# A change to a kernel

A Trainium2 kernel in Tile for eight cores. Each change is traced through the code before it is run; then its result is given, and at the end why.

## The inputs

From the reference program:

~~~python
D_MODEL = 1024
BATCH = 1
SEQ = 256
DEPTH = 2
MEM_LEN = 256
CONV_WIDTH = 256
CONV_K = 3
RET_HEADS = 4
RET_QK_DIM = 64
RET_V_DIM = 128
RET_CHUNK = 128
RET_QK = RET_HEADS * RET_QK_DIM
RET_V = RET_HEADS * RET_V_DIM
ROPE_BASE = 10000.0
SG_GROUPS = 4
SG_GROUP_DIM = 64
SG_WIDTH = SG_GROUPS * SG_GROUP_DIM
SG_CHUNK = 128
N_BRANCH = 3
XA_HEADS = 4
XA_HEAD_DIM = D_MODEL // XA_HEADS
D_FF = -(-8 * D_MODEL // (3 * 256)) * 256
EPS = 1e-6
IN_WIDTHS = (CONV_WIDTH, CONV_WIDTH, CONV_WIDTH,
             RET_QK, RET_QK, RET_V, RET_V,
             2 * SG_WIDTH,
             N_BRANCH * D_MODEL)
IN_COLS = int(sum(IN_WIDTHS))
IN_SPLITS = [int(s) for s in np.cumsum(IN_WIDTHS)[:-1]]
kernel_name = "hybrid_conv_retention_sgu_xattn_block"
_drawn_inputs = setup_float32
def setup_float32(seed: int = 0) -> dict:
    key = jax.random.key(0)
    ks = jax.random.split(key, 32)
    L = DEPTH
    f32 = jnp.float32
    def w(k, shape, fan_in):
        return jax.random.normal(k, shape, f32) * (fan_in ** -0.5)
    def gain(k, shape):
        return 1.0 + 0.02 * jax.random.normal(k, shape, f32)
    return {
        "x": jax.random.normal(ks[0], (BATCH, SEQ, D_MODEL), f32),
        "mem": jax.random.normal(ks[1], (BATCH, MEM_LEN, D_MODEL), f32),
        "norm_mix": gain(ks[2], (L, D_MODEL)),
        "w_in": w(ks[3], (L, D_MODEL, IN_COLS), D_MODEL),
        "conv_w": 0.5 * jax.random.normal(ks[4], (L, CONV_K, CONV_WIDTH), f32),
        "w_a_out": w(ks[5], (L, CONV_WIDTH, D_MODEL), CONV_WIDTH),
        "ret_gn": gain(ks[6], (L, RET_V)),
        "w_b_out": w(ks[7], (L, RET_V, D_MODEL), RET_V),
        "sg_ln": gain(ks[8], (L, SG_WIDTH)),
        "sg_w": w(ks[9], (L, SG_GROUPS, SG_CHUNK, SG_CHUNK), SG_CHUNK),
        "sg_b": 1.0 + 0.1 * jax.random.normal(ks[10], (L, SG_GROUPS, SG_CHUNK), f32),
        "w_c_out": w(ks[11], (L, SG_WIDTH, D_MODEL), SG_WIDTH),
        "w_o": w(ks[12], (L, D_MODEL, D_MODEL), D_MODEL),
        "norm_xa": gain(ks[13], (L, D_MODEL)),
        "norm_mem": gain(ks[14], (L, D_MODEL)),
        "xa_q": w(ks[15], (L, D_MODEL, D_MODEL), D_MODEL),
        "xa_k": w(ks[16], (L, D_MODEL, D_MODEL), D_MODEL),
        "xa_v": w(ks[17], (L, D_MODEL, D_MODEL), D_MODEL),
        "xa_o": w(ks[18], (L, D_MODEL, D_MODEL), D_MODEL),
        "norm_ffn": gain(ks[19], (L, D_MODEL)),
        "w1": w(ks[20], (L, D_MODEL, D_FF), D_MODEL),
        "w3": w(ks[21], (L, D_MODEL, D_FF), D_MODEL),
        "w2": w(ks[22], (L, D_FF, D_MODEL), D_FF),
        "final_norm": gain(ks[23], (D_MODEL,)),
    }
def setup_float32(seed=0):
    import zlib
    import numpy as np
    out = dict(_drawn_inputs(seed))
    spreads = {}
    factors = {'ret_gn': 6.311,
     'sg_ln': 8.0,
     'norm_xa': 8.0,
     'norm_mem': 8.0,
     'norm_ffn': 3.065,
     'final_norm': 2.906}
    for name, (base, spread) in spreads.items():
        noise = np.random.default_rng([zlib.crc32(name.encode()), seed]).standard_normal(out[name].shape)
        drawn = base * np.exp(spread * noise) if base else spread * noise
        out[name] = __import__('jax').numpy.asarray(drawn.astype(out[name].dtype))
    for name, factor in factors.items():
        out[name] = (out[name] * factor).astype(out[name].dtype)
    return out
def setup_inputs():
    return {k: jnp.asarray(v).astype(jnp.bfloat16) for k, v in setup_float32(0).items()}
~~~

## The kernel

This version passes the check below. Parts that the changes do not touch are left out, as marked.

~~~python
import numpy as np
import concourse.bass as bass
from concourse import mybir
F32 = mybir.dt.float32
BF = mybir.dt.bfloat16
FP = mybir.dt.float16
ACT = mybir.ActivationFunctionType
ALU = mybir.AluOpType
AX = mybir.AxisListType
ET = mybir.EngineType
EPS = 1e-6
ALL = ("core_a", "core_b", "hbm")
# ... lines 13 to 55 left out
def kernel(tc, ins, outs):
    nc = tc.nc
    V, S, G, PE, Q = nc.vector, nc.scalar, nc.gpsimd, nc.tensor, nc.sync
# ... lines 59 to 65 left out
    with ExitStack() as es:
        wp = es.enter_context(tc.sbuf_pool(name="wp", bufs=1))
        xp = es.enter_context(tc.sbuf_pool(name="xp", bufs=1))
        tp = es.enter_context(tc.sbuf_pool(name="tp", bufs=1))
        cp = es.enter_context(tc.psum_pool(name="cp", bufs=1))
        def T(shape, dt, name, tag=None, bufs=1):
            return tp.tile(shape, dt, name=name, tag=tag or name, bufs=bufs)
        def W(shape, dt, name, tag=None):
            return wp.tile(shape, dt, name=name, tag=tag or name)
        cnt = [0]
        def BK(i, dt=F32):
            cnt[0] += 1
            return cp.tile([128, 512 if dt == F32 else 1024], dt, name=f"k{i}_{cnt[0]}", tag=f"b{i}")
# ... lines 79 to 90 left out
        X2, X3, X4, FFR = (xp.tile([128, 2, 8, 128], FP, name=nm) for nm in ("X2", "X3", "X4", "FFR"))
# ... lines 92 to 138 left out
        wA, wZ, wC, wG = {}, {}, {}, {}
        wa, wb, wc, wo_, wk, wq, wv, xo, w1, w3, w2 = ({} for _ in range(11))
# ... lines 141 to 143 left out
        def load_A(l):
            w = w_in(l)
            A = wA[l] = W([128, 8, 256], BF, f"wA{l}", "wA")
            for a in range(2):
                ks = slice(a * 4, a * 4 + 4)
# ... lines 149 to 151 left out
        def load_Z(l):
            w = w_in(l)
            Z = wZ[l] = W([128, 8, 448], BF, f"wZ{l}", "wZ")
            for a in range(2):
                ks = slice(a * 4, a * 4 + 4)
# ... lines 157 to 164 left out
        def load_gates(l):
            w = w_in(l)
            t = wG[l] = W([128, 8, 3, 128], BF, f"wG{l}", "wG")
            for i in range(3):
                for a in range(2):
                    ks = slice(a * 4, a * 4 + 4)
                    D(t[:, ks, i], w[:, ks, bass.ds(2816 + i * 1024 + pid_s * 128, 128)])
# ... lines 172 to 239 left out
        wz = W([128, 256], BF, "wz")
        G.memset(wz[:], 0.0)
        onef = W([128, 128], F32, "onef")
        oneb = W([128, 1], BF, "oneb")
        mhalf = W([128, 2], F32, "mhalf")
        zp = W([32, 258], FP, "zp")
        hdp = [W([128, 384], FP, f"hdp{c}") for c in range(2)]
        G.memset(onef[:], 1.0)
        G.memset(oneb[:], 1.0)
        G.memset(mhalf[:], -0.5)
        G.memset(zp[:], 0.0)
        for c in range(2):
            G.memset(hdp[c][:], 0.0)
        idf = W([128, 128], F32, "idf")
        idh = W([128, 128], FP, "idh")
# ... lines 255 to 257 left out
        def FB(dt=F32):
            fbank[0] = 13 - fbank[0]
            return BK(fbank[0], dt)
        def warm(n, w=256):
            if n:
                ps = FB()
                for _ in range(n):
                    PE.matmul(ps[:, 0:w], wz[:, 0:128], wz[:, 0:w], start=True, stop=True)
        warm(16)
        psg = BK(5, BF)
        PE.transpose(psg[:, 0:56], gvec[:], idb[0:56, 0:56])
        gT = W([128, 56], F32, "gT")
        V.tensor_copy(gT[:], psg[:, 0:56])
        V.tensor_scalar(gT[:, 16:32], gT[:, 16:32], 1.0 / 16.0, None, ALU.mult)
        gmT = W([128, 2, 8], F32, "gmT")
        def split_gain(dst, src):
            V.tensor_scalar(dst[:, 1], src, 2097153.0, None, ALU.mult)
            V.tensor_tensor(dst[:, 0], dst[:, 1], src, ALU.subtract)
            V.tensor_tensor(dst[:, 0], dst[:, 1], dst[:, 0], ALU.subtract)
            V.tensor_tensor(dst[:, 1], src, dst[:, 0], ALU.subtract)
        gxs = W([128, 2, 8], F32, "gxs")
# ... lines 279 to 284 stand in the diff
        def gfin(k): return gT[:, 48 + k:48 + k + 1]
        def small_prep(l):
            r = small_raw[l]
            f = W([32, 3], F32, f"cvf{l}")
            V.tensor_copy(f[:], r["cvw"][:])
            t = cvd[l] = W([32, 3, 32], FP, f"cvd{l}")
            for i in range(3):
                V.tensor_scalar(t[:, i], idf[0:32, 0:32], f[:, i:i + 1], None, ALU.mult)
            for dct, nm in ((gnt, "gn"), (sgb, "sgb")):
                dct[l] = W([128, 1], F32, f"{nm}f{l}")
                V.tensor_copy(dct[l][:], r[nm][:])
            ps = BK(7, BF)
            PE.transpose(ps[:, 0:128], r["sgw"][:], idb)
            t = sgw[l] = W([128, 128], F32, f"wsT{l}")
            V.tensor_tensor(t[:], ps[:, 0:128], trilT, ALU.mult)
        def rstd_of(out, src, n, scale, eps, l):
            t = T([128, 2], F32, f"rt_{out.name}", tag="rst_t", bufs=2)
            V.tensor_scalar(t[:, 0:n], src, scale, eps, ALU.mult, ALU.add)
            G.tensor_tensor(out[:, 0:n], t[:, 0:n], mhalf[:, 0:n], ALU.pow)
        with tc.collective(replica_groups=GROUPS, shared_outs=[t[:] for t in shared], sems=len(keys)) as cc:
# ... lines 305 to 311 left out
            def fill(n=1):
                for _ in range(min(n, len(fill_q))):
                    fill_q.pop(0)()
            mmT = {}
            tabs = {}
            def mem_sq(c):
                if c == 0:
                    tabs["mss"] = T([128, 2], F32, "mss")
                    tabs["mr"] = T([128, 2], F32, "mr")
                junk = T([128, 1024], BF, f"junkm{c}", tag="junkt")
                S.activation(junk[:], memn[:, c], ACT.Square, accum_out=tabs["mss"][:, c:c + 1])
                if c == 1:
                    rstd_of(tabs["mr"], tabs["mss"][:], 2, 1.0 / 1024, EPS, 0)
            def mem_spread():
                dm = T([128, 2, 128], F32, "dm", tag="dg")
                ps = FB()
                for c in range(2):
                    V.tensor_scalar(dm[:, c], idf[:], tabs["mr"][:, c:c + 1], None, ALU.mult)
                    PE.matmul(ps[:, c * 128:(c + 1) * 128], onef[:], dm[:, c], start=True, stop=True)
                Rm = tabs["Rm"] = W([128, 256], F32, "Rm")
                S.activation(Rm[:], ps[:, 0:256], ACT.Copy)
# ... lines 333 to 335 left out
            def mm_half(l, j):
                if j == 0:
                    mmT[l] = W([128, 2 - l, 8, 256], FP, f"mm{l}")
                ps = FB(BF)
# ... lines 340 to 344 left out
                tabs["mm", j] = pv
            def mm_evac(l, j):
                pv = tabs["mm", j]
                for k4 in range(4):
                    k = 4 * j + k4
                    for t in range(2 - l):
                        g = gmT[:, 1, k:k + 1] if l else gms[:, t, k:k + 1]
                        if j == 1:
                            S.activation(mmT[l][:, t, k], pv[:, k4], ACT.Copy, scale=g)
                        else:
                            V.tensor_scalar(mmT[l][:, t, k], pv[:, k4], g, None, ALU.mult)
            def t_K(l, db, half):
                n = 2 - l
                if db == 0 and half == 0:
                    tabs["kt", l] = T([128, 2, n, 256], FP, f"kt{l}", tag="kt")
                if half == 0:
                    tabs["kps"] = FB()
                ps = tabs["kps"]
                kt = tabs["kt", l]
                for k in range(half * 4, half * 4 + 4):
                    for t in range(n):
# ... lines 366 to 378 stand in the diff
                ps = FB(BF)
                for k in range(8):
                    PE.transpose(ps[:, k * 128:(k + 1) * 128], wq[l][:, k, db * 128:(db + 1) * 128], idb)
                o = tabs["wqT", l][:, db]
                if db == 0:
                    S.activation(o, ps[:].rearrange("p (k d) -> p k d", k=8), ACT.Copy)
                else:
                    V.tensor_copy(o, ps[:].rearrange("p (k d) -> p k d", k=8))
            def t_A(l, j):
                n = 2 - l
                if j == 0:
                    tabs["A", l] = W([128, n, 8, 256], FP, f"At{l}", "At")
                At, kt, wqT = tabs["A", l], tabs["kt", l], tabs["wqT", l]
                ps = FB()
                for kk in range(2):
                    k = 2 * j + kk
                    i = 0
                    for db in range(2):
                        for t in range(n):
                            PE.matmul(ps[:, kk * 256:kk * 256 + 256], wqT[:, db, k], kt[:, db, t], start=(i == 0), stop=(i == 2 * n - 1))
                            i += 1
                po = ps[:].rearrange("p (k m) -> p k m", k=2)
                for kk in range(2):
                    S.activation(At[:, 0, 2 * j + kk], po[:, kk], ACT.Copy, scale=gxa(l, 2 * j + kk))
                if n == 2:
                    for kk in range(2):
                        k = 2 * j + kk
                        V.scalar_tensor_tensor(At[:, 1, k], po[:, kk], gxa(l, k), At[:, 0, k], ALU.mult, ALU.subtract)
# ... lines 407 to 413 stand in the diff
            def t_B(l, hh):
                if hh == 0:
                    tabs["B", l] = W([128, 4, 2, 128], FP, f"Bm{l}")
                ps = FB()
# ... lines 418 to 420 left out
                        PE.matmul(ps[:, q * 128:(q + 1) * 128], vtr[l][:, 2 * h + dh, mt * 128:(mt + 1) * 128], xo[l][:, 2 * h + dh],
                                  start=(dh == 0), stop=(dh == 1))
# ... lines 423 to 430 stand in the diff
                    L.append(lambda: t_V(l))
# ... lines 432 to 446 stand in the diff
            xres = None
            for l in range(2):
                n = 2 - l
                DT = F32 if l == 0 else FP
                ident = idf if l == 0 else idh
                if l == 0:
                    ss = T([128, 2], F32, "xss")
                    junk = T([128, 1024], BF, "junk2", tag="junkt")
                    for c in range(2):
                        S.activation(junk[:], xn[:, c], ACT.Square, accum_out=ss[:, c:c + 1])
                    rst = T([128, 2], F32, "rst0")
                    rstd_of(rst, ss[:], 2, 1.0 / 1024, EPS, 0)
                    Ht = [T([128, 8, 2, 128], FP, f"H{t}", tag=f"H{t}") for t in range(2)]
                    H = [h[:].rearrange("p k c r -> p c k r") for h in Ht]
                    for bank, ks in ((3, (0, 1, 2)), (4, (3, 4, 5)), (5, (6, 7))):
                        ps = BK(bank, BF)
                        pv = ps[:].rearrange("p (k c r) -> p k c r", k=4, c=2)
                        for i, k in enumerate(ks):
                            for c in range(2):
                                PE.transpose(pv[:, i, c], xn[:, c, k * 128:(k + 1) * 128], idb)
                        for i, k in enumerate(ks):
                            for t in range(2):
                                if bank == 3:
                                    S.activation(Ht[t][:, k], pv[:, i], ACT.Copy, scale=gxs[:, t, k:k + 1])
                                else:
# ... lines 472 to 483 stand in the diff
                psZ = BK(1)
                psAo = psA[:].rearrange("p (b f) -> p b f", b=4)[:, 0:4:3]
                def bank_a():
                    for k in ((0, 3, 1, 4, 2, 5, 6, 7) if l == 0 else range(8)):
                        for t in range(n):
                            st, sp = (k == 0 and t == 0), (k == 7 and t == n - 1)
                            PE.matmul(psA[:, 128:320], H[t][:, 0, k], wAl[:, k, 64:256], start=st, stop=sp, skip_group_check=True)
                            PE.matmul(psAo, own(t, k), wAl[:, k].rearrange("p (b f) -> p b f", b=2), start=False, stop=sp, skip_group_check=True)
                if l == 1:
                    pst = BK(3)
# ... lines 494 to 500 left out
                def f_ro():
                    V.tensor_scalar(roh[:], ro[:], 0.5, None, ALU.mult)
                    V.tensor_tensor(ro2[:, 0:1], ro[:], ro[:], ALU.mult)
                    V.tensor_tensor(ro2[:, 1:2], ro[:], roh[:], ALU.mult)
# ... lines 505 to 512 stand in the diff
                def f_stat():
                    if l == 1:
                        sq_stat(sq, 0, pst, 0)
                        sq_stat(sq, 1, pst, 1)
                        rstd_of(rst, pst[:, 0:2], 2, 1.0 / 1024, EPS, l)
                    V.tensor_tensor(d[:], rst[:, 1:2], rst[:, 0:1], ALU.subtract)
                    V.scalar_tensor_tensor(ro[:], d[:], flag, rst[:, 0:1], ALU.mult, ALU.add)
# ... lines 520 to 523 left out
                def f_v():
                    S.activation(rt("vO", [128, 128], DT)[:], psA[:, 384:512], ACT.Copy)
                    S.activation(rt("vP", [128, 128], DT)[:], psA[:, 192:320], ACT.Copy)
                def f_rope():
                    t1, t2 = rt("rp1", [128, 3, 64], F32), rt("rp2", [128, 3, 64], F32)
                    tr = rt("tr", [128, 3, 64], DT)
                    qk = psA[:, 0:192].rearrange("p (i f) -> p i f", i=3)
                    V.tensor_tensor(t1[:], qk, rope[:, 0], ALU.mult)
                    V.tensor_tensor(t2[:, :, 0:32], qk[:, :, 32:64], rope[:, 1, :, 0:32], ALU.mult)
                    V.tensor_tensor(t2[:, :, 32:64], qk[:, :, 0:32], rope[:, 1, :, 32:64], ALU.mult)
                    V.tensor_tensor(tr[:], t1[:], t2[:], ALU.add)
                def f_pqt():
                    pqt = R_["pqt"] = BK(3, DT)
                    for i in range(3):
                        PE.transpose(pqt[0:64, i * 128:(i + 1) * 128], R_["tr"][:, i], ident[:])
                def f_qT():
                    S.activation(rt("qT", [64, 3, 128], DT)[:], R_["pqt"][0:64, 0:384].rearrange("p (i c) -> p i c", i=3), ACT.Copy)
# ... lines 541 to 544 left out
                def f_psR():
                    ps = R_["psR"] = BK(4)
                    for c in range(2):
                        PE.matmul(ps[:, c * 128:(c + 1) * 128], onef[:], R_["dg"][:, c], start=True, stop=True)
                def f_Rb():
                    Rb = rt("Rb", [128, 256], F32)
                    S.activation(Rb[:], R_["psR"][:, 0:256], ACT.Copy)
                    R2 = rt("R2", [32, 256], F32)
                    G.tensor_tensor(R2[:], Rb[0:32], Rb[0:32], ALU.mult)
                def f_S():
                    ps = R_["psS"] = BK(4)
                    qT = R_["qT"]
                    for i in range(2):
                        PE.matmul(ps[:, i * 128:(i + 1) * 128], qT[:, 1 + i], qT[:, 0], start=True, stop=True)
                def f_Sm():
                    V.tensor_tensor(rt("Sm", [128, 2, 128], DT)[:], R_["psS"][:, 0:256].rearrange("p (a c) -> p a c", a=2), dec2[:], ALU.mult)
                def f_O():
                    ps = R_["psO"] = BK(0)
                    PE.matmul(ps[:, 0:128], R_["Sm"][:, 0], R_["vO"][:], start=True, stop=False)
                    PE.matmul(ps[:, 0:128], R_["Sm"][:, 1], R_["vP"][:], start=False, stop=True)
                def f_ostat():
                    st6, mv, rg = rt("st6", [128, 6], F32), rt("mv", [128, 2], F32), rt("rg", [128, 2], F32)
                    V.bn_stats(st6[:], R_["psO"][:, 0:128])
                    V.bn_aggr(mv[:], st6[:])
                    rstd_of(rg, mv[:, 1:2], 1, ro2[:, 0:1], EPS, l)
                def f_c1():
                    c1 = rt("c1", [128, 1], F32)
                    V.tensor_tensor(c1[:], R_["rg"][:, 0:1], ro2[:, 1:2], ALU.mult)
                    V.tensor_scalar(rt("dgc", [128, 128], DT)[:], ident[:], c1[:], None, ALU.mult)
                def f_thg():
                    S.activation(rt("thg", [128, 128], F32)[:], psZ[:, 320:448], ACT.Tanh, scale=roh[:])
                def f_sgt():
                    V.scalar_tensor_tensor(rt("sgt", [128, 128], F32)[:], R_["thg"][:], 1.0, psZ[:, 320:448], ALU.add, ALU.mult)
                def f_r1():
                    V.scalar_tensor_tensor(rt("r1", [128, 128], DT)[:], R_["psO"][:, 0:128], R_["mv"][:, 0:1], R_["sgt"][:], ALU.subtract, ALU.mult)
# ... lines 580 to 588 left out
                def f_z1():
                    zx, zs = (rt(nm, [128, 320], F32) for nm in ("zx", "zs"))
                    S.activation(zx[:], psZ[:, 0:320], ACT.Copy, scale=ro[:])
                    S.activation(zs[:], psZ[:, 0:320], ACT.Square, scale=ro[:])
                    V.scalar_tensor_tensor(zs[:], zs[:], 1.0 / 0.044715, zx[:], ALU.add, ALU.mult)
                def f_z2():
                    S.activation(R_["zs"][:], R_["zs"][:], ACT.Tanh, scale=0.7978845608028654 * 0.044715)
                def f_z3():
                    zx = R_["zx"]
                    V.scalar_tensor_tensor(zx[:], R_["zs"][:], 1.0, zx[:], ALU.add, ALU.mult)
                    z6, zmv, zr = rt("z6", [128, 6], F32), rt("zmv", [128, 2], F32), rt("zr", [128, 2], F32)
                    V.bn_stats(z6[:], zx[:, 64:320])
                    V.bn_aggr(zmv[:], z6[:])
                    rstd_of(zr, zmv[:, 1:2], 1, 1.0, 4 * EPS, l)
                def f_vh():
                    V.scalar_tensor_tensor(rt("vh", [128, 64], DT)[:], R_["zx"][:, bass.ds(64 + jv * 32, 64)], R_["zmv"][:, 0:1], lnt[l][:], ALU.subtract, ALU.mult)
                def f_wsr():
                    V.tensor_scalar(rt("wsr", [128, 128], DT)[:], sgw[l][:], R_["zr"][:, 0:1], None, ALU.mult)
                def f_psV():
                    ps = R_["psV"] = BK(4)
                    PE.matmul(ps[:, 0:64], R_["wsr"][:], R_["vh"][:], start=True, stop=True)
                def f_yc():
                    V.scalar_tensor_tensor(rt("yc", [128, 64], DT)[:], R_["psV"][:, 0:64], sgb[l][:], R_["zx"][:, 0:64], ALU.add, ALU.mult)
                def f_pyt():
                    ps = R_["pyt"] = BK(0, DT)
                    PE.transpose(ps[0:64, 0:128], R_["yc"][:], ident[:])
                def f_sgp():
                    sgp = rt("sgp", [64, 128], FP)
                    S.activation(sgp[:], R_["pyt"][0:64, 0:128], ACT.Copy, scale=0.5)
                    exch("sg", l, sgp[:], "R p f -> S p R f")
                def f_conv():
                    psC = R_["psC"] = BK(2)
                    pc = psC[0:96, 0:256].rearrange("p (c r) -> p c r", c=2)
                    for k in range(8):
                        PE.matmul(pc, wCl[:, k], H[0][:, :, k], start=(k == 0), stop=(k == 7))
                def f_cev():
                    psC = R_["psC"]
                    ac, ab = rt("ac", [32, 256], F32), rt("ab", [32, 256], F32)
                    S.activation(ac[:], psC[32:64, 0:256], ACT.Copy)
                    S.activation(ab[:], psC[64:96, 0:256], ACT.Copy)
                    G.tensor_tensor(ac[:], ac[:], R_["R2"][:], ALU.mult)
                def f_ab():
                    ab = R_["ab"]
                    G.tensor_tensor(ab[:], ab[:], R_["Rb"][0:32], ALU.mult)
                def f_zp():
                    V.tensor_tensor(zp[:, 2:258], R_["psC"][0:32, 0:256], R_["ac"][:], ALU.mult)
                def f_tap():
                    for i in range(3):
                        PE.matmul(R_["psC"][0:32, 256:512], cvd[l][:, i], zp[:, i:i + 256], start=(i == 0), stop=(i == 2))
                def f_cvp():
                    cvp = rt("cvp", [32, 256], FP)
                    V.tensor_tensor(cvp[:], R_["psC"][0:32, 256:512], R_["ab"][:], ALU.mult)
                    exch("cv", l, cvp[:], "R (t p) f -> S (R p) t f", sizes={"t": 2, "p": 16})
                gth = T([128, 3, 2, 128], F32, f"gth{l}", tag="gth")
                gb = {}
                def gate(i, hf):
                    if hf == 0:
                        gb[i] = (BK(5) if i == 0 else FB(), 0)
                    b, o = gb[i]
                    ps = b[:, o:o + 256].rearrange("p (c r) -> p c r", c=2)
                    for k in range(hf * 4, hf * 4 + 4):
                        PE.matmul(ps, wGl[:, k, i], H[0][:, :, k], start=(k == 0), stop=(k == 7))
                def gpost(i):
                    b, o = gb[i]
                    ps = b[:, o:o + 256].rearrange("p (c r) -> p c r", c=2)
                    V.tensor_tensor(gth[:, i], ps, R_["Rb"][:].rearrange("p (c r) -> p c r", c=2), ALU.mult)
                    S.activation(gth[:, i], gth[:, i], ACT.Tanh, scale=0.5)
                if l == 0:
                    bank_a()
                    mem_sq(0)
                    f_dg()
# ... lines 660 to 731 stand in the diff
                m3 = T([128, 2, 128], F32, f"m3{l}", tag="m3")
                pac = [BK(1), BK(2)]
                pyb = [BK(3), BK(4)]
# ... lines 735 to 739 left out
                for c in range(2):
                    V.scalar_tensor_tensor(m1[:, c], gth[:, 0, c], 1.0, pac[c][:, 0:128], ALU.add, ALU.mult)
                    V.scalar_tensor_tensor(m2[:, c], gth[:, 2, c], 1.0, pac[c][:, 128:256], ALU.add, ALU.mult)
                    G.tensor_tensor(m1[:, c], m1[:, c], m2[:, c], ALU.add)
# ... lines 744 to 747 left out
                for c in range(2):
                    V.scalar_tensor_tensor(m3[:, c], gth[:, 1, c], 1.0, pyb[c][:, 0:128], ALU.add, ALU.mult)
                    if n == 2:
                        V.tensor_tensor(m3[:, c], m3[:, c], m1[:, c], ALU.add)
                        S.activation(mgp[:, c, 0], m3[:, c], ACT.Copy)
                        V.tensor_tensor(mgp[:, c, 1], m3[:, c], mgp[:, c, 0], ALU.subtract)
                    else:
                        V.tensor_tensor(mgp[:, c, 0], m3[:, c], m1[:, c], ALU.add)
                    exch(f"mg{c}", l, mgp[:, c], "R p t f -> S p R t f")
                if l == 0:
                    psx = FB(BF)
                    for c in range(2):
                        PE.transpose(psx[:, c * 128:(c + 1) * 128], xs[:, c], idb)
                    xres = T([128, 256], F32, "xres0", tag="xres", bufs=2)
                    V.tensor_copy(xres[:], psx[:, 0:256])
                    fill(3)
                    depth[0] = 4
                    load_A(1)
                    load_Z(1)
                    load_C(1)
                else:
                    fill(6)
                p2 = [BK(5), BK(0)]
                x2h = T([128, 2, 128], FP, f"x2h{l}", tag="x2h")
                x2 = T([128, 256], F32, f"x2f{l}", tag="xres", bufs=2)
                for c in range(2):
                    cs = slice(c * 128, c * 128 + 128)
# ... lines 775 to 777 left out
                    V.scalar_tensor_tensor(x2h[:, c], p2[c][:, 0:128], 0.5, xres[:, cs], ALU.mult, ALU.add)
                    exch(f"x2{c}", l, x2h[:, c], "R p f -> S p R f")
                for c in range(2):
                    cs = slice(c * 128, c * 128 + 128)
                    V.scalar_tensor_tensor(x2[:, cs], p2[c][:, 0:128], 0.5, xres[:, cs], ALU.mult, ALU.add)
                if l == 0:
                    fill(3)
                    load_gates(1)
                    load_wk(1)
                    load_wv(1)
                    load_wq(1)
                else:
                    fill(20)
                At = tabs["A", l]
                x2o = X2[:, bass.ds(nv, 1)].rearrange("p o k f -> p (o k) f")
                sqa = T([128, 8, 128], BF, f"sqa{l}", tag="sqa")
                V.tensor_tensor(sqa[:, 0:5], x2o[:, 0:5], x2o[:, 0:5], ALU.mult)
                x2a = X2[:, bass.ds(na, 1)].rearrange("p o k f -> p (o k) f")
                S.activation(sqa[:, 5:8], x2a[:, 5:8], ACT.Square)
                psc = BK(1)
                for k in range(8):
# ... lines 799 to 801 left out
                    if k == 4:
                        psa = BK(2)
# ... lines 804 to 811 left out
                Pm = T([128, 256], FP, f"Pm{l}", tag="Pm")
# ... lines 813 to 815 left out
                dgp = T([128, 128], FP, f"dgp{l}", tag="dgp")
                V.tensor_scalar(dgp[:], idh[:], sm[:], None, ALU.mult)
                ppt = BK(3)
                for mt in range(2):
                    PE.matmul(ppt[:, mt * 128:(mt + 1) * 128], Pm[:, mt * 128:(mt + 1) * 128], dgp[:], start=True, stop=True)
                ptp = T([128, 2, 128], FP, f"ptp{l}", tag="ptp")
                S.activation(ptp[:], ppt[:, 0:256].rearrange("p (m r) -> p m r", m=2), ACT.Copy)
                exch("pt", l, ptp[:], "R p t f -> S p R t f")
                if l == 0:
                    fill(20)
# ... lines 826 to 829 left out
                    fill(2)
                else:
                    for k in range(8):
                        V.tensor_scalar(gfd[:, k], idh[:], gfin(k), None, ALU.mult)
                    warm(10)
                Bm = tabs["B", l]
                p3 = [BK(4), BK(5)]
                x3h = T([128, 2, 128], FP, f"x3h{l}", tag="x3h")
                x3 = T([128, 256], F32, f"x3f{l}", tag="xres", bufs=2)
                for c in range(2):
                    cs = slice(c * 128, c * 128 + 128)
                    for h in range(4):
                        for mt in range(2):
                            PE.matmul(p3[c][:, 0:128], Bm[:, h, mt], ptr[:, 2 * h + c, mt], start=(h == 0 and mt == 0), stop=(h == 3 and mt == 1))
                    V.tensor_tensor(x3h[:, c], p3[c][:, 0:128], x2[:, cs], ALU.add)
                    exch(f"x3{c}", l, x3h[:, c], "R p f -> S p R f")
# ... lines 846 to 852 stand in the diff
                pu = [[BK(0), BK(1)], [BK(2), BK(3)]]
                hT = T([128, 2, 3, 128], FP, f"hT{l}", tag="hT")
                ffp = T([128, 2, 8, 128], FP, f"ffp{l}", tag="ffp")
                def ffn_mid(c):
                    th = T([128, 352], F32, f"th{l}{c}", tag="th", bufs=2)
                    S.activation(th[:], pu[c][0][:, 0:352], ACT.Tanh, scale=rfh[c][:])
                    V.scalar_tensor_tensor(th[:], th[:], 1.0, pu[c][0][:, 0:352], ALU.add, ALU.mult)
                    V.scalar_tensor_tensor(hdp[c][:, 0:352], th[:], rf2[c][:], pu[c][1][:, 0:352], ALU.mult, ALU.mult)
                def ffn_T(c):
                    pt = BK(4 + c, FP)
                    for i in range(3):
                        PE.transpose(pt[:, i * 128:(i + 1) * 128], hdp[c][:, i * 128:(i + 1) * 128], idh[:])
                    S.activation(hT[:, c], pt[:, 0:384].rearrange("p (i r) -> p i r", i=3), ACT.Copy)
# ... lines 866 to 873 stand in the diff
                        PE.matmul(pu[c][1][:, 0:352], hf[:, c, k], w3[l][:, k], start=(k == 0), stop=(k == 7))
                        if k == 3:
                            sq_stat(sq, c, psf[c], 0)
                            rf = T([128, 1], F32, f"rf{l}{c}", tag="rf", bufs=2)
                            rstd_of(rf, psf[c][:, 0:1], 1, 1.0 / 1024, EPS, l)
                            rfh[c] = T([128, 1], F32, f"rfh{l}{c}", tag="rfh", bufs=2)
# ... lines 880 to 893 stand in the diff
                        ffn_T(1)
                    for b in range(2):
                        ps = BK(2 * c + b)
# ... lines 897 to 903 left out
                        else:
                            S.activation(ffp[:, c, 0:4], pv, ACT.Copy)
                    exch(f"ff{c}", l, ffp[:, c], "R p S f -> S p R f", a2a=True)
                p4 = [BK(4), BK(5)]
# ... lines 908 to 918 stand in the diff
                for c in range(2):
                    cs = slice(c * 128, c * 128 + 128)
                    for k in range(8):
                        PE.matmul(p4[c][:, 0:128], idh[:], FFR[:, c, k], start=(k == 0), stop=(k == 7))
                    V.tensor_tensor(x4h[:, c], p4[c][:, 0:128], x3[:, cs], ALU.add)
                    exch(f"x4{c}", l, x4h[:, c], "R p f -> S p R f")
                if l == 0:
                    xres = T([128, 256], F32, "x4f", tag="xres", bufs=2)
# ... lines 927 to 934 stand in the diff
            for c in range(2):
                S.activation(sq[:, c, 0:4], X4[:, c, 0:4], ACT.Square)
                V.tensor_tensor(sq[:, c, 4:8], X4[:, c, 4:8], X4[:, c, 4:8], ALU.mult)
            for c in range(2):
                pst = BK(5)
                sq_stat(sq, c, pst, 0)
                rl = T([128, 1], F32, f"rl{c}")
                rstd_of(rl, pst[:, 0:1], 1, 1.0 / 1024, EPS, 1)
                for b in range(2):
                    ps = BK(2 * c + b)
                    for k4 in range(4):
                        PE.matmul(ps[:, k4 * 128:(k4 + 1) * 128], X4[:, c, 4 * b + k4], gfd[:, 4 * b + k4], start=True, stop=True)
# ... lines 947 to 949 left out
                    else:
                        S.activation(o, ps[:], ACT.Copy, scale=rl[:])
                for b in range(2):
                    Q.dma_start(out=outs[0][0, c * 128:(c + 1) * 128, b * 512:(b + 1) * 512], in_=ott[:, c, b * 512:(b + 1) * 512])
~~~

## The check

Each version is built for the chip and then run in the instruction-level simulator with its race detector on. The run must end, and the outputs must be finite and agree with the reference within bounds. A version can fail by a data race, a semaphore race, a deadlock, NaN or inf, wrong values, a read of memory that it has not written, or a refusal by the build. The simulator fills memory that was never written with NaN and refuses most reads of bytes that still belong to an earlier tile. Tile gives a tile its slot at its first write; tiles of one tag take their slots in the order in which the code first writes them, while other ready work may be reordered; a deadlock over slots is found when the kernel is built.

## Change 1, to the kernel above

~~~diff
--- before.py
+++ after.py
@@ -279,6 +279,12 @@
         gms = W([128, 2, 8], F32, "gms")
         split_gain(gxs, gT[:, 0:8])
         gfd = W([128, 8, 128], FP, "gfd")
+        gb16 = W([128, 2, 2, 8], BF, "gb16")
+        for i, o in ((0, 0), (1, 32)):
+            V.tensor_copy(gb16[:, i], gT[:, o:o + 16].rearrange("p (l k) -> p l k", l=2))
+        def gain_mul(out, in_, i, l, ks):
+            n = ks.stop - ks.start
+            V.tensor_tensor(out[:, ks], in_[:, ks], gb16[:, i, l, ks].unsqueeze(2).to_broadcast([128, n, 128]), ALU.mult)
         def gmix(l, k): return gT[:, l * 8 + k:l * 8 + k + 1]
         def gxa(l, k): return gT[:, 16 + l * 8 + k:16 + l * 8 + k + 1]
         def gffn(l, k): return gT[:, 32 + l * 8 + k:32 + l * 8 + k + 1]
@@ -366,13 +372,18 @@
                         PE.matmul(ps[:, 0:256], wk[l][:, k, db * 128:(db + 1) * 128], mmT[l][:, t, k],
                                   start=(k == 0 and t == 0), stop=(k == 7 and t == n - 1))
                 if half == 1:
-                    if n == 2:
-                        kf = T([128, 256], F32, f"kf{l}{db}", tag="kf")
-                        V.tensor_tensor(kf[:], ps[:, 0:256], tabs["Rm"][:], ALU.mult)
-                        S.activation(kt[:, db, 0], kf[:], ACT.Copy)
-                        V.tensor_tensor(kt[:, db, 1], kf[:], kt[:, db, 0], ALU.subtract)
-                    else:
-                        V.tensor_tensor(kt[:, db, 0], ps[:, 0:256], tabs["Rm"][:], ALU.mult)
+                    tabs["kp", l, db] = ps
+                    if l:
+                        kt_evac(l, db)
+            def kt_evac(l, db):
+                kt, ps = tabs["kt", l], tabs["kp", l, db]
+                if l == 0:
+                    kf = T([128, 256], F32, f"kf{l}{db}", tag="kf")
+                    V.tensor_tensor(kf[:], ps[:, 0:256], tabs["Rm"][:], ALU.mult)
+                    S.activation(kt[:, db, 0], kf[:], ACT.Copy)
+                    V.tensor_tensor(kt[:, db, 1], kf[:], kt[:, db, 0], ALU.subtract)
+                else:
+                    V.tensor_tensor(kt[:, db, 0], ps[:, 0:256], tabs["Rm"][:], ALU.mult)
             def t_wqT(l, db):
                 if db == 0:
                     tabs["wqT", l] = T([128, 2, 8, 128], BF, f"wqT{l}", tag="wqT")
@@ -407,7 +418,8 @@
             def t_V(l):
                 ps = FB()
                 for k in range(8):
-                    PE.matmul(ps[:, 0:256], wv[l][:, k], mmT[l][:, 0, k], start=(k == 0), stop=(k == 7))
+                    for t in range(2 - l):
+                        PE.matmul(ps[:, 0:256], wv[l][:, k], mmT[l][:, t, k], start=(k == 0 and t == 0), stop=(k == 7 and t == 1 - l))
                 vt = T([128, 256], FP, f"vt{l}", tag="vt")
                 V.tensor_tensor(vt[:], ps[:, 0:256], tabs["Rm"][:], ALU.mult)
                 exch("vt", l, vt[:], "R p f -> S p R f")
@@ -423,8 +435,6 @@
                 V.tensor_copy(tabs["B", l][:, 2 * hh:2 * hh + 2], ps[:].rearrange("p (a b c) -> p a b c", a=2, b=2))
             def queue_tabs(l):
                 L = []
-                for db in range(2):
-                    L.append(lambda db=db: t_wqT(l, db))
                 if l:
                     for j in range(2):
                         L.append(lambda j=j: (mm_half(1, j), mm_evac(1, j)))
@@ -432,15 +442,19 @@
                     for db in range(2):
                         for half in range(2):
                             L.append(lambda db=db, half=half: t_K(l, db, half))
-                for j in range(4):
-                    L.append(lambda j=j: t_A(l, j))
-                if not l:
+                    for db in range(2):
+                        L.append(lambda db=db: t_wqT(l, db))
+                    for j in range(4):
+                        L.append(lambda j=j: t_A(l, j))
+                else:
+                    for db in range(2):
+                        L.append(lambda db=db: t_wqT(l, db))
                     L.append(lambda: t_V(l))
+                    for j in range(4):
+                        L.append(lambda j=j: t_A(l, j))
                 for hh in range(2):
                     L.append(lambda hh=hh: t_B(l, hh))
                 fill_q.extend(L)
-            def prescale(w, l, k, eng):
-                eng.tensor_scalar(w.bitcast(FP), w, gmix(l, k), None, ALU.mult)
             def sq_stat(sq, c, ps, col):
                 for k in range(8):
                     PE.matmul(ps[:, col:col + 1], sq[:, c, k], oneb[:], start=(k == 0), stop=(k == 7))
@@ -472,12 +486,16 @@
                                     V.tensor_scalar(Ht[t][:, k], pv[:, i], gxs[:, t, k:k + 1], None, ALU.mult)
                     wAl, wZl, wCl, wGl = (w[0][:] for w in (wA, wZ, wC, wG))
                 else:
-                    H = [X4]
+                    Hg = T([128, 2, 8, 128], FP, "Hg", tag="H0")
+                    H = [Hg]
                     sq = T([128, 2, 8, 128], BF, "sqm", tag="sq")
                     for c in range(2):
-                        S.activation(sq[:, c, 0:4], X4[:, c, 0:4], ACT.Square)
-                        V.tensor_tensor(sq[:, c, 4:8], X4[:, c, 4:8], X4[:, c, 4:8], ALU.mult)
-                    wAl, wZl, wCl, wGl = (w[1][:].bitcast(FP) for w in (wA, wZ, wC, wG))
+                        for a in range(2):
+                            gain_mul(Hg[:, c], X4[:, c], 0, 1, slice(4 * a, 4 * a + 4))
+                    S.activation(sq[:, 0], X4[:, 0], ACT.Square)
+                    S.activation(sq[:, 1, 0:4], X4[:, 1, 0:4], ACT.Square)
+                    V.tensor_tensor(sq[:, 1, 4:8], X4[:, 1, 4:8], X4[:, 1, 4:8], ALU.mult)
+                    wAl, wZl, wCl, wGl = (w[1][:] for w in (wA, wZ, wC, wG))
                 def own(t, k):
                     return H[t][:, bass.ds(np_, 1), k].rearrange("p o f -> p (o f)")
                 psA = BK(0)
@@ -505,8 +523,8 @@
                     V.tensor_tensor(rk2[:, 0:1], rst[:, 0:1], rst[:, 0:1], ALU.mult)
                     V.tensor_scalar(dec2[:, 0], dec[:, 0], ro2[:, 0:1], None, ALU.mult)
                     V.tensor_scalar(dec2[:, 1], dec[:, 1], rk2[:, 0:1], None, ALU.mult)
-                def bank_z():
-                    for k in range(8):
+                def bank_z(ks=range(8)):
+                    for k in ks:
                         for t in range(n):
                             st, sp = (k == 0 and t == 0), (k == 7 and t == n - 1)
                             PE.matmul(psZ[:, 0:448], own(t, k), wZl[:, k], start=st, stop=sp)
@@ -660,72 +678,75 @@
                     mm_gains()
                     f_stat(), f_ro()
                     f_psR()
-                    f_rope(), f_v(), f_Rb()
-                    mem_sq(1)
+                    f_rope(), f_v()
                     mm_half(0, 0)
                     mm_half(0, 1)
+                    warm(4)
                     f_pqt(), f_qT()
                     mm_evac(0, 0)
                     mm_evac(0, 1)
+                    warm(4)
                     f_S(), f_Sm()
                     t_K(0, 0, 0)
+                    f_Rb()
+                    mem_sq(1)
                     f_O(), f_ostat()
+                    small_prep(0)
                     bank_z()
-                    small_prep(0)
-                    mem_spread()
                     for k in range(8):
                         eng = V if k % 8 > 2 else G
                         eng.tensor_tensor(Ht[0][:, k], Ht[0][:, k], Ht[1][:, k], ALU.add)
                     f_thg(), f_z1(), f_sgt()
                     f_r1(), f_c1(), f_z2()
                     t_K(0, 0, 1)
+                    mem_spread()
                     f_prt(), f_rtp()
                     f_conv()
-                    f_z3()
+                    f_z3(), f_vh()
                     t_K(0, 1, 0)
                     f_cev()
-                    f_zp(), f_vh(), f_ab()
-                    t_K(0, 1, 1)
+                    f_zp(), f_ab()
+                    gate(0, 0)
                     f_wsr()
                     f_psV(), f_yc()
-                    gate(0, 0)
                     f_tap(), f_cvp()
                     f_pyt(), f_sgp()
                     gate(0, 1)
+                    t_K(0, 1, 1)
                     gpost(0)
-                    for j in range(2):
-                        G.tensor_tensor(mmT[0][:, 0, 4 * j:4 * j + 4], mmT[0][:, 0, 4 * j:4 * j + 4], mmT[0][:, 1, 4 * j:4 * j + 4], ALU.add)
                     for i in range(1, 3):
                         gate(i, 0), gate(i, 1), gpost(i)
+                    kt_evac(0, 0), kt_evac(0, 1)
                     queue_tabs(0)
-                    fill(1)
                 else:
                     bank_a()
+                    f_rope(), f_v()
                     f_stat()
-                    bank_z()
-                    f_rope(), f_v()
+                    bank_z(range(4))
+                    f_pqt(), f_qT()
+                    bank_z(range(4, 8))
                     f_ro()
-                    f_pqt(), f_qT()
+                    f_z1(), f_thg()
+                    f_S(), f_Sm()
+                    gate(0, 0)
                     f_dg()
-                    f_S(), f_Sm()
-                    f_psR()
-                    f_z1(), f_thg()
+                    f_O(), f_ostat()
                     f_conv()
-                    f_z2(), f_sgt(), f_Rb()
-                    f_O(), f_ostat(), f_r1()
-                    f_z3(), f_cev()
-                    gate(0, 0)
-                    f_c1()
+                    f_z2(), f_sgt(), f_r1()
+                    f_psR(), f_Rb()
+                    gate(0, 1)
+                    f_c1(), f_z3()
                     f_prt(), f_rtp()
-                    f_vh(), f_wsr(), f_zp()
+                    f_cev()
+                    f_vh(), f_zp(), f_ab()
+                    gate(1, 0)
+                    f_wsr()
                     f_psV(), f_yc()
-                    f_ab()
-                    gate(0, 1)
-                    f_tap()
-                    f_pyt(), f_sgp(), f_cvp()
-                    gpost(0)
-                    for i in (1, 2):
-                        gate(i, 0), gate(i, 1), gpost(i)
+                    f_tap(), f_cvp()
+                    f_pyt(), f_sgp()
+                    gate(1, 1)
+                    gpost(0), gpost(1)
+                    gate(2, 0), gate(2, 1), gpost(2)
                 mgp = T([128, 2, n, 128], FP, f"mgp{l}", tag="mgp")
                 m1 = T([128, 2, 128], F32, f"m1{l}", tag="m1")
                 m2 = T([128, 2, 128], F32, f"m2{l}", tag="m2")
@@ -846,7 +867,10 @@
                 for c in range(2):
                     cs = slice(c * 128, c * 128 + 128)
                     V.tensor_tensor(x3[:, cs], p3[c][:, 0:128], x2[:, cs], ALU.add)
-                warm(10)
+                if l == 0:
+                    fill(3)
+                else:
+                    warm(6)
                 hf = T([128, 2, 8, 128], FP, f"hf{l}", tag="hf")
                 sq = T([128, 2, 8, 128], BF, f"sqf{l}", tag="sq")
                 psf = [BK(4), BK(5)]
@@ -866,8 +890,8 @@
                 rfh, rf2 = {}, {}
                 for c in range(2):
                     S.activation(sq[:, c], X3[:, c], ACT.Square)
-                    for k in range(8):
-                        V.tensor_scalar(hf[:, c, k], X3[:, c, k], gffn(l, k), None, ALU.mult)
+                    for a in range(4):
+                        gain_mul(hf[:, c], X3[:, c], 1, l, slice(2 * a, 2 * a + 2))
                 for c in range(2):
                     for k in range(8):
                         PE.matmul(pu[c][0][:, 0:352], hf[:, c, k], w1[l][:, k], start=(k == 0), stop=(k == 7))
@@ -880,14 +904,7 @@
                             V.tensor_scalar(rfh[c][:], rf[:], 0.5, None, ALU.mult)
                             rf2[c] = T([128, 1], F32, f"rf2{l}{c}", tag="rf2", bufs=2)
                             V.tensor_tensor(rf2[c][:], rf[:], rfh[c][:], ALU.mult)
-                    if l == 0 and c == 0:
-                        for k in range(8):
-                            prescale(wA[1][:, k], 1, k, V)
                     ffn_mid(c)
-                    if l == 0 and c == 0:
-                        small_prep(1)
-                        for k in range(4):
-                            prescale(wZ[1][:, k], 1, k, V)
                 ffn_T(0)
                 for c in range(2):
                     if c == 1:
@@ -908,11 +925,7 @@
                 if l == 0:
                     load_wo(1)
                     load_ffn(1)
-                    for k in range(4, 8):
-                        prescale(wZ[1][:, k], 1, k, V)
-                    for k in range(8):
-                        prescale(wC[1][:, k], 1, k, V)
-                    warm(4)
+                    fill(1)
                 else:
                     warm(4)
                 x4h = T([128, 2, 128], FP, f"x4h{l}", tag="x4h")
@@ -927,8 +940,7 @@
                     for c in range(2):
                         cs = slice(c * 128, c * 128 + 128)
                         V.tensor_tensor(xres[:, cs], p4[c][:, 0:128], x3[:, cs], ALU.add)
-                    for k in range(8):
-                        prescale(wG[1][:, k].rearrange("p a b -> p (a b)"), 1, k, V)
+                    small_prep(1)
                     fill(3)
             sq = T([128, 2, 8, 128], BF, "sqe", tag="sq")
             ott = T([128, 2, 1024], BF, "ott", tag="H0")
~~~

### Trace

1. The diff, hunk by hunk.
 - New `gb16` [128,2,2,8] BF and `gain_mul`, a broadcast multiply on V.
 - `t_K` stores its PSUM tile as `tabs["kp", l, db]`; `kt_evac` does the evacuation, deferred at layer 0.
 - `t_V` contracts over `2 - l` parts of `mmT`.
 - `queue_tabs` reorders its items; `prescale` is gone.
 - Layer 1 uses `Hg` under tag `H0`, with unscaled bf16 weights.
 - `bank_z(ks)` can be split.
 - The layer 0 and layer 1 sequences are reordered. Two `warm(4)` are added, and the hi/lo add into `mmT[0]` and the `fill(1)` after `queue_tabs(0)` are removed.
 - The FFN uses `fill(3)` or `warm(6)`, `gain_mul` for `hf`, and a moved `small_prep(1)`. `fill(1)` replaces `warm(4)` at layer 0.

2. `gb16[:, 0]` copies `gT` columns 0:16 and `gb16[:, 1]` columns 32:48. `gmix` reads l*8+k and `gffn` reads 32+l*8+k, so the columns match. Only columns 16:32 are scaled by 1/16. The gains arrive as bf16 inputs, so the bf16 copy loses nothing. In `gain_mul` both sides are [128, n, 128], with n = 4 for the mix and 2 for the FFN; all operands are in SBUF and start at partition 0. Slices 0:4 and 4:8, and 0:2 to 6:8, cover all eight k. Legal and complete.

3. Does `Hg` collide with `Ht[0]` under tag `H0`? Both are 4096 bytes per partition. The readers of `Ht[0]` (`bank_a`, `bank_z`, the in-place add on V and G, `f_conv`, the gates) are all in layer 0, and `ott` takes the slot after the layer 1 gates. The order H0, Hg, ott has no cycle. The weights are bf16 against an fp16 `Hg`, the same mix that layer 0 already multiplies. All four `bitcast(FP)` reads of layer 1 weights went together with every `prescale`, so no half-scaled weight remains.

4. `f_Rb` now follows `f_S` at layer 0, yet both use bank 4: `psR` is `BK(4)`, then `psS` is `BK(4)`. Can this lock? `psS` needs the slot of `psR`, which is freed by `S.activation(Rb[:], R_["psR"][:, 0:256], ACT.Copy)`. That copy needs only `f_psR`, so it is ready without `psS` and may go ahead of it. No cycle.

5. The filler banks 6 and 7 alternate; call them a and b. `mm_half(0,0)` takes a, `mm_half(0,1)` b, `warm` a, `warm` b, `t_K(0,0,0)` a, `mem_spread` b, `t_K(0,1,0)` a, gate 1 b, gate 2 a. The first `warm` needs `mm_evac(0,0)`, which depends on `mm_half(0,0)` and the gains, not on `warm`. `t_K(0,1,0)` needs `kt_evac(0,0)`, which stands later in the code. It depends on `t_K(0,0,1)` and `Rm`; `Rm` comes from `mem_spread` on bank b. Neither depends on `t_K(0,1,0)`. Gate 2 needs `kt_evac(0,1)`, which depends on `t_K(0,1,1)` and on `kf`, freed by `kt_evac(0,0)`. `small_prep` on bank 7 either precedes `mem_spread` on b or follows the first K tile on a; neither reaches back to its own wait. The chains end, provided ready work may move ahead of a waiting first write, which Tile allows.

6. `t_V` at layer 0 reads `mmT[0][:, 0, k]` and `[:, 1, k]`. With the add removed these are still the high and low parts, so their sum is unchanged. `start` is at k=0, t=0 and `stop` at k=7, t=`1 - l`: t=1 for layer 0, t=0 for layer 1. One group per bank, closed correctly.

7. Layer 1 order. `f_Sm` reads `dec2`; might `f_dg`, now later, write it? `dec2` needs `ro2`, written by `f_ro`. Layer 0 calls `f_dg()` before `f_stat(), f_ro()`, so the `dec2` write cannot sit in `f_dg`. `f_Rb` precedes `f_cev`, `f_ab` and every `gpost`. `f_z3` precedes `f_vh`, and `f_r1` precedes `f_pyt` on bank 0. `bank_z` in halves 0..3 and 4..7 starts at k=0 and stops at k=7.

8. Layer 1 queue count. The new list is 2 mm, `t_V`, 4 `t_K`, 2 `t_wqT`, 4 `t_A`, 2 `t_B`, which is 15. Pops visible after it could be queued: `fill(2)`, `fill(3)`, `fill(1)`, `fill(3)`, then `fill(6)` and `fill(20)` in layer 1. These cover all 15 before `At = tabs["A", l]`.

9. Layer 0 queue count. The new list is wqT0, wqT1, V, A0, A1, A2, A3, B0, B1: nine items. The old list was wqT0, wqT1, A0..A3, V, B0, B1. Old printed pops before `At = tabs["A", l]`: `fill(1)`, `fill(3)`, `fill(3)` = 7, ending with A3 as item 6 and V as item 7. New printed pops: the `fill(1)` is deleted, leaving `fill(3)` after `xres` (wqT0, wqT1, V) and `fill(3)` after `x2` (A0, A1, A2). That is six; A3 is the seventh.

10. What does A3 write? `t_A(0, 3)` has k = 6 and 7: it writes `At[:, 0, 6]`, `At[:, 0, 7]` and `At[:, 1, 6:8]`. The next printed pop is `fill(20)` after `exch("pt", ...)`, which comes after the `for k in range(8)` loop into `psc`, the softmax and `ptp`. The tile is taken from `At` just before that loop. The loop's matmuls (lines 799 to 801) are left out, as are lines 735 to 739, 744 to 747 and 775 to 777, where another pop could stand; they are not guessed at. On the printed lines, k=6 and k=7 read columns that no earlier instruction wrote.

11. Could a late write be moved ahead of the read? A reader traced before the writer gives a write-after-read edge, so A3 stays after it. `At` is a `W` tile under its own tag, and layer 0 is its first use, so those bytes hold the fill of never-written memory.

12. Remaining: `small_prep(1)` runs before layer 1 uses `cvd[1]`, `sgw[1]` and `sgb[1]`. `load_wv(1)` and `load_wq(1)` are traced after V and both wqT of layer 0. Both close.

13. Weighing: the reordered bank waits and new multiplies hold. The deleted `fill(1)`, with V moved before the A items, leaves A3 one pop short on every schedule, unless a left-out line pops. The expected first failure is the read of unwritten `At[:, :, 6:8]` in layer 0.

Verdict before the run: it reads memory that it has not written, or goes out of bounds (chance of passing: 35 in 100).

### Result

The version deadlocked.

~~~text
concourse.bass_interp.DeadlockException: Deadlock detected!
Tile k6_21_575 (needed by I-576, InstMatmult from kernel.py::372) is waiting for a slot of tag 'b6' of pool 'cp' (bufs=1); all of that tag's slots are held by k6_15_449.
Tile wG1_862 (needed by I-863, InstDMACopy from kernel.py::120) is waiting for a slot of tag 'wG' of pool 'wp' (bufs=1); all of that tag's slots are held by wG0_177.
If the tiles on a line above must be live at the same time, raise bufs= for their tag or give some of them another tag.
Core 0, ins I-577, InstMatmult from kernel.py::372 deadlocked waiting for instruction I-576, InstMatmult from kernel.py::372 to start in instruction I-577
Core 0, ins I-578, InstMatmult from kernel.py::372 deadlocked waiting for instruction I-577, InstMatmult from kernel.py::372 to start in instruction I-578
Core 0, ins I-592, InstMatmult from kernel.py::668 deadlocked waiting for instruction I-583, InstMatmult from kernel.py::372 to start in instruction I-592
Core 0, ins I-593, InstMatmult from kernel.py::668 deadlocked waiting for instruction I-592, InstMatmult from kernel.py::668 to start in instruction I-593
Core 0, ins I-594, InstMatmult from kernel.py::668 deadlocked waiting for instruction I-593, InstMatmult from kernels/tile_own_3
~~~

## Trying a fix

`k6_21_575` is the tile of `t_K(0, 1, 0)`; `k6_15_449` is that of `t_K(0, 0, 0)`. Only `kt_evac(0, 0)` frees it, now after the gates. I-592, a `gate` matmul, waits for I-583, a K matmul it does not read: PE keeps code order. If V does too, the evacuation stands behind `f_yc`, whose `f_psV` stands behind I-576. Deferring `kt_evac` set this off; the cut message shows no V chain. `wG1_862` waits for `wG0_177`, which those gates read. Each evacuation must precede the bank's next first write; gate 2 needs `kt_evac(0, 1)` likewise. By the printed count `t_K(1, 1, 0)` holds bank 7 across `small_prep(1)`, the same slip. Step 9's missing pop needs mending too.

~~~diff
--- before.py
+++ after.py
@@ -704,4 +704,5 @@
                     f_conv()
                     f_z3(), f_vh()
+                    kt_evac(0, 0)
                     t_K(0, 1, 0)
                     f_cev()
@@ -714,8 +715,8 @@
                     gate(0, 1)
                     t_K(0, 1, 1)
+                    kt_evac(0, 1)
                     gpost(0)
                     for i in range(1, 3):
                         gate(i, 0), gate(i, 1), gpost(i)
-                    kt_evac(0, 0), kt_evac(0, 1)
                     queue_tabs(0)
                 else:
@@ -803,5 +804,5 @@
                     V.scalar_tensor_tensor(x2[:, cs], p2[c][:, 0:128], 0.5, xres[:, cs], ALU.mult, ALU.add)
                 if l == 0:
-                    fill(3)
+                    fill(len(fill_q) - 2)
                     load_gates(1)
                     load_wk(1)
@@ -941,6 +942,6 @@
                         cs = slice(c * 128, c * 128 + 128)
                         V.tensor_tensor(xres[:, cs], p4[c][:, 0:128], x3[:, cs], ALU.add)
+                    fill(3)
                     small_prep(1)
-                    fill(3)
             sq = T([128, 2, 8, 128], BF, "sqe", tag="sq")
             ott = T([128, 2, 1024], BF, "ott", tag="H0")
~~~

Both evacuations now follow their matmuls and `mem_spread`, and precede the next use of bank 6. `fill(len(fill_q) - 2)` runs everything through A3 and leaves B0 and B1, whatever a left-out line pops. `small_prep(1)` now follows the closing of `t_K(1, 1, 1)` and still precedes layer 1. No tile is added. The remaining risk is another bank wait or exchange order in left-out lines, or an error bound, which the first deadlock hid; a pass is more likely than not. Chance of passing: 77 in 100.

The patched version passed the check.

The run confirms that the printed cycle is gone; it was not run on a chip. The patch cures the fault and gives up deferring K's evacuations past the gates. By the printed order, `kt_evac(0, 0)` could likely stand as late as just before `f_psV(), f_yc()`. So "Each evacuation must precede the bank's next first write" above is stricter than the rule. The refill count and the move of `small_prep(1)` rest on printed pops, with left-out lines open. No run tested them alone, so neither is proven needed.

## Why change 1 failed

The rule comes from the message: a first write waits for its slot, and here, where PE keeps code order, later matmuls wait for it to start. The read that frees a slot must therefore not stand, in its own engine's order, behind work that needs those matmuls. V's waits are not printed, but only V's order can hold this read. Before the change, `t_K` evacuated at once under `if half == 1:`, ahead of the next K tile.

On a chip. The build stops while the instructions are being ordered, so no program exists and nothing reaches a chip.

The trace in hindsight. Step 5 went wrong. It found the exact wait, "`t_K(0,1,0)` needs `kt_evac(0,0)`, which stands later in the code", then closed it by letting `kt_evac` pass the stuck work. That other ready work may be reordered does not say that it will be.

The same step missed a second cycle: `gate(2, 0)` on bank 6 needs `kt_evac(0, 1)`, which follows `gpost(2)`, a reader of that gate. Step 4's hand-over closes even in code order, since the S work ahead of `f_Rb` needs nothing that stands behind `f_S`.

Step 12 checked `small_prep(1)` only against its later uses. By the printed pops it also waits on bank 7 for `t_K(1, 1, 0)`, whose closing `t_K(1, 1, 1)` is popped only by the `fill(3)` after it; left-out lines could shift that count. Step 13 then carried step 5's false conclusion into its verdict by writing that the reordered bank waits hold.

Steps 9 and 10's forecast of a short queue was never reached in the failing run. The recount stands on the printed pops: 3 + 3 = 6 against seven items through A3. In the patched version `fill(len(fill_q) - 2)` pops four of the six items left by the first `fill(3)`, so seven in all. It passed, but that does not show whether the old count was short, since left-out lines may pop.

To carry over. When a change delays the evacuation of a rotating one-slot PSUM tile and the engines keep code order, as PE does here, check in each engine's code order that the freeing read does not stand behind work that needs the tile's next user or anything queued behind that user; do not close the wait on permitted reordering.
